# A change to a kernel

A Trainium2 kernel in raw Bass. Each change is traced through the code before it is run; then its result is given, and at the end why.

## The inputs

From the reference program:

~~~python
D_MODEL = 1024
BATCH = 1
SEQ = 256
DEPTH = 2
DN_HEADS = 8
DN_DK = 128
DN_DV = 128
DN_CONV = 4
DN_CHUNK = 64
SB_HEADS = 8
SB_DH = 64
SB_BLOCK = 128
D_FF = 3584
N_EXPERTS = 8
TOP_K = 2
MOE_BLOCK = 128
EPS = 1e-6
N_DENSE = (DEPTH + 1) // 2
N_MOE = DEPTH // 2
N_BRANCH = 2
DN_QK = DN_HEADS * DN_DK
DN_V = DN_HEADS * DN_DV
SB_W = SB_HEADS * SB_DH
_WIDTHS = (2 * DN_QK + DN_V, DN_V, DN_HEADS, DN_HEADS, SB_W, SB_W, SB_W, N_BRANCH * D_MODEL)
IN_COLS = sum(_WIDTHS)
SPLIT_AT = tuple(int(s) for s in np.cumsum(_WIDTHS)[:-1])
N_A_LAYERS = DEPTH // 2
N_B_LAYERS = DEPTH - N_A_LAYERS
D_FF_2 = 2816
RMS_EPS = 1e-6
S5_GROUP_CH = 16
S5_GROUPS = D_MODEL // S5_GROUP_CH
S5_STATE = 64
DT_MIN = 0.001
DT_MAX = 0.1
N_HEADS = 16
HEAD_DIM = D_MODEL // N_HEADS
N_KV_HEADS = 4
Q_PER_KV = N_HEADS // N_KV_HEADS
CMP_LEN = 32
CMP_STRIDE = 16
CMP_HIDDEN = 2 * HEAD_DIM
SEL_LEN = 64
SEL_TOPN = 8
WIN = 512
WIN_QB = 128
SEL_QB = 64
N_BRANCH_2 = 3
ATTN_SCALE = HEAD_DIM ** -0.5
def setup_inputs(seed=0):
    out = dict(first_inputs(seed))
    for name, value in second_inputs(seed + 1).items():
        if name != "x":
            out[name + "_2"] = value
    return out
def setup_inputs(seed=0):
    import zlib
    import numpy as np
    out = dict(_drawn_inputs(seed))
    spreads = {}
    factors = {'dn_out_norm': 4.417,
     'router_b': 4.964,
     'ffn1_norm_2': 4.886,
     'mix_norm_2': 6.028,
     'ffn2_norm_2': 5.365,
     's5_a_re_2': 64.0,
     's5_a_im_2': 2.705,
     's5_log_dt_2': 2.775,
     's5_b_re_2': 3.764,
     's5_b_im_2': 3.806,
     's5_c_re_2': 3.769,
     's5_c_im_2': 3.762,
     'kv_norm_2': 8.0,
     'k_norm_cmp_2': 36.566,
     'k_norm_slc_2': 8.0,
     'k_norm_win_2': 8.0,
     'cmp_pos_k_2': 8.0,
     'q_norm_2': 8.0,
     'cmp_pos_v_2': 8.0}
    for name, (base, spread) in spreads.items():
        noise = np.random.default_rng([zlib.crc32(name.encode()), seed]).standard_normal(out[name].shape)
        drawn = base * np.exp(spread * noise) if base else spread * noise
        out[name] = __import__('jax').numpy.asarray(drawn.astype(out[name].dtype))
    for name, factor in factors.items():
        out[name] = (out[name] * factor).astype(out[name].dtype)
    return out
~~~

## The kernel

This version passes the check below. Parts that the changes do not touch are left out, as marked.

~~~python
from contextlib import ExitStack
import concourse.bass as bass
from concourse import mybir
import numpy as np
F32 = mybir.dt.float32
U32 = mybir.dt.uint32
F32R = mybir.dt.float32r
ALU = mybir.AluOpType
ACT = mybir.ActivationFunctionType
AX = mybir.AxisListType.X
P = 128
TOK = 256
NT = TOK // P
D = 1024
KT = D // P
# ... lines 16 to 23 left out
PAIRS = 32
# ... lines 25 to 32 left out
    at, out = 0, {}
# ... lines 34 to 59 left out
UPDATED = (1, 2, 3, 4, 6, 7, 8, 10, 11)
FINAL_NORM = 4
def program(nc, A):
    ctx = ExitStack()
    with ctx:
        def sb(name, cols, dt=F32):
            return ctx.enter_context(nc.sbuf_tensor(name, [P, cols], dt))
        sems = {}
        def sem(name):
            if name not in sems:
                sems[name] = ctx.enter_context(nc.semaphore(name))
            return sems[name]
# ... lines 72 to 76 left out
        def event(name):
            for group, names in ATTENTION.items():
                if name in names:
                    return sem(group), names.index(name) + 1
        def mixer(name, l):
            for group, names in MIXER.items():
                if name in names:
                    return sem(group), l * len(names) + names.index(name) + 1
        def at(name, count, stage=0, total=None):
            return sem(name), stage * (TOTAL[name] if total is None else total) + count
# ... lines 87 to 92 left out
        WORK = 28160
        HB, FSB, FGB = WORK, WORK + 2048, WORK + 3072
        with nc.sbuf_tensor("before_gathered", [P, 8192], F32), nc.sbuf_tensor("gathered", [P, 8192], F32) as GATHERED:
            pass
        with nc.sbuf_tensor("big", [P, WORK], F32) as BIG, nc.sbuf_tensor("tail", [P, 4096], F32) as TAIL:
# ... lines 98 to 100 left out
        H = TAIL[:, 0:KT * TOK]
# ... lines 102 to 110 left out
        SM = sb("small", 1280)
        SMU = sb("small_idx", 32, U32)
        PS = ctx.enter_context(nc.psum_tensor("banks", [P, 8 * 512], F32))
        bank = [PS[:, b * 512:(b + 1) * 512] for b in range(8)]
        def view(t, off, dims, p0=0, pn=P):
            if t is BIG and off >= WORK:
                t, off = TAIL, off - WORK
            a = t if isinstance(t, bass.AP) else t[:, :]
            row = a.ap[0][0]
            return bass.AP(tensor=a.tensor, offset=a.offset + p0 * row + off, ap=[[row, pn]] + dims)
# ... lines 121 to 124 left out
        ident = con("ident")
# ... lines 126 to 131 left out
        SQ0 = HB
        EG, WT, ST = FSB, FGB, HB
        LTS, UBUF = HB, SLOT["D"]
        OD, OSB = SLOT["E"], SLOT["F"]
        ZB, VT = CONV + 2048, HB + 1024
        SP = (FSB, CONV + 5120, SBQ, SBQ + 768)
        GR, YE, YT, SELT, XW, XH, XL = 0, 2048, 4096, 6144, 16384, 22528, 23552
# ... lines 139 to 150 stand in the diff
        QB, OB, LG, PT, CPT = 0, 2048, 4096, 10240, HB
        ROW = 512
        GROUPS = 8
        SRCD, POSM, HID_A = (SRC, FSB), 384, KT2
        KCW, ROWS = 4 * NCMP, 4 * 16 - 1
# ... lines 156 to 162 left out
        def big(off, width, p0=0, pn=P):
            if off >= WORK:
                return TAIL[p0:p0 + pn, off - WORK:off - WORK + width]
            return BIG[p0:p0 + pn, off:off + width]
# ... lines 167 to 170 left out
        def half(b, t):
            return bank[b][:, t * TOK:(t + 1) * TOK]
# ... lines 173 to 241 left out
        def _(sp):
# ... lines 243 to 292 left out
            first = -(-rest // RING)
# ... lines 294 to 310 left out
        def _(pe):
# ... lines 312 to 315 left out
            def cols_unit(n, dst, kt=KT, tiles=2, src=H, rounds=0, width=TOK, src_off=0, normed=None, quarter=None):
                arrived(n, rounds)
                for t in range(tiles):
                    for k in range(kt):
                        if normed is not None and t == 0:
                            pe.wait_ge(*at("normed", k + 1, normed))
# ... lines 322 to 325 left out
                                       start=(k == 0), stop=(k == kt - 1))
                mm.then_inc(sem("unit_done"), 1)
            def norm(i, b, SQ0=SQ0):
                for t in range(KT):
                    if t % 2 == 0:
# ... lines 331 to 336 stand in the diff
                        norm(0, 7)
                    pe.wait_ge(sem("weighted"), (n + 1) * KT)
                    for t in range(2):
                        for chain in range(2):
                            mm = pe.matmul(bank[n // 2][:, 2 * (n % 2) + t:2 * (n % 2) + t + 1],
# ... lines 342 to 351 left out
            def beta_gates(l, k):
                pe.wait_ge(*at("normed", k + 1, 2 * l))
                for n in range(NT):
                    mm = pe.matmul(bank[6][:, n * 16:n * 16 + 16], H[:, k * TOK + n * P:k * TOK + (n + 1) * P],
                                   par("w_ba", 16, l * 128 + k * 16), start=(k == 0 and n == 0), stop=(k == KT - 1),
                                   skip_group_check=True)
                if k % 2:
                    mm.then_inc(sem("ba"), 1)
            def ada_later(first, count, o, col):
                pe.wait_ge(sem("ada_weighed"), (first + count) * WEIGH_OPS)
# ... lines 362 to 381 left out
            def cols_split(n, dst, room, first=None, low=HB):
                for t in range(2):
                    for k in range(KT):
                        if first is not None and t == 0 and k % 2 == 0:
                            pe.wait_ge(*at("h_low", k // 2 + 1, INPUTS[first]))
# ... lines 387 to 414 left out
            def delta(l):
# ... lines 416 to 424 left out
                for which in (1, 0):
                    for b in range(4):
# ... lines 427 to 433 left out
                        mm.then_inc(sem("kk"), 1)
# ... lines 435 to 474 left out
                def z(h):
                    p0 = 64 * (h % 2)
# ... lines 477 to 484 left out
                    pe.matmul(o[:, TOK:TOK + P], BIG[p0:p0 + 64, SBK + j + P:SBK + j + 2 * P],
                              BIG[p0:p0 + 64, SBQ + j + P:SBQ + j + 2 * P], start=True, stop=True).then_inc(sem("z_ps"), 1)
# ... lines 487 to 562 left out
            def stick(l):
                for h in range(HEADS):
                    if h % 2 == 0:
                        pe.wait_ge(*at("stick_p", h // 2 + 1, l, 4))
                    p0 = 64 * (h % 2)
# ... lines 568 to 735 left out
            def ffn_split(name, blocks, base, room):
                n, sp0, b0 = UN[name], SPLITS[name], SPLIT_BLOCKS[name]
                def step(p, i=0):
# ... lines 739 to 745 left out
                    if which < 2:
# ... lines 747 to 751 left out
                        else:
                            cols_split(n + p, lambda t: half(2 * (b % 2) + which, t), room, name if p == 0 else None)
                    else:
                        pe.wait_ge(sem("g_low"), i * 2 + (b0 + b + 1))
                        def out(o, f):
                            c = (f * KT + o) * P
                            g = (b % 2) * 512 + f * TOK
                            return product(half(4 + o // 2, o % 2), parts(w_high(room, n + p) + c, P),
                                           ring_low[r][:, c:c + P], parts(FSB + g, TOK), parts(FGB + g, TOK),
                                           p == 4 and f == 0 and o % 2 == 0, True, skip_group_check=True)
                        if p == 3 * blocks - 1:
                            if name == "ffn":
# ... lines 764 to 771 stand in the diff
                                mm = out(o, 1)
                                if o % 2 and o < KT - 1:
                                    mm.then_inc(sem("bank_out"), 1)
                        else:
                            for f in range(2):
# ... lines 777 to 798 left out
            for l in range(LAYERS):
# ... lines 800 to 812 left out
                for k in range(KT):
                    pe.wait_ge(*at("normed", k + 1, 3))
                    for n in range(NT):
                        mm = pe.matmul(bank[0][:, n * 8:n * 8 + 8], H[:, k * TOK + n * P:k * TOK + (n + 1) * P],
                                       par("router_w", 8, k * 8), start=(k == 0 and n == 0), stop=(k == KT - 1),
                                       skip_group_check=True)
# ... lines 819 to 836 left out
            for t in range(KT):
                if t % 2 == 0:
                    pe.wait_ge(*at("norm_sq", t // 2 + 1, SUMMED.index(FINAL_NORM)))
# ... lines 840 to 852 left out
            pe.wait_ge(sem("bt"), 1)
            def glu_row(k):
                pe.wait_ge(sem("y_gelu"), k + 1)
                for u in range(2):
                    n = UN["glu"] + u
                    if k == 0:
                        arrived(n)
                    for t in range(2):
                        mm = pe.matmul(half(6 + u, t), tile(n, k * 2 + t), big(YB + k * TOK, TOK), start=(k == 0 and t == 0),
                                       stop=(k == KT - 1), skip_group_check=True)
                    if k == KT - 1:
# ... lines 864 to 869 stand in the diff
                        x = 255 + n * P - 16 * c - 31
# ... lines 871 to 902 stand in the diff
            for u in range(2, 4):
                cols_unit(UN["glu"] + u, lambda t: half(u - 2, t), src=BIG, src_off=YB)
            ffn2("ffn2_0")
            norm(8, 0)
            def turn_values(t0, o):
                for n in range(NT):
                    for m in range(2):
                        mm = pe.transpose(o[:, (n * 2 + m) * P:(n * 2 + m + 1) * P], big(KV + (t0 + m) * TOK + n * P, P), ident)
                return mm
            def kv_unit(u):
                cols_unit(UN["kv"] + u, lambda t: half(u, t), normed=None if u else 8)
# ... lines 914 to 960 left out
            def qhead(h, n):
                p0 = 64 * (h % 2)
                return BIG[p0:p0 + 64, QB + (h // 2) * TOK + n * P:QB + (h // 2) * TOK + (n + 1) * P]
            def logits(i):
                g, br = i // 2, i % 2
                pe.wait_ge(sem("q_normed"), g + 1)
                for hh in range(4):
                    h = 4 * g + hh
                    p0 = 64 * (h % 2)
                    if i:
                        pe.wait_ge(sem("logits_out"), 4 * (i - 1) + hh + 1)
                    kk = KD + br * 1024 + g * TOK
# ... lines 973 to 990 left out
            def weigh_values(i, r, hh):
                g, br = i // 2, i % 2
                h = 4 * g + hh
                p0 = 64 * (h % 2)
# ... lines 995 to 997 left out
                pe.matmul(o, big(VN + br * 512 + g * 64, 64), big(pt_at(i, hh), TOK), start=(br == 0 and hh < 2), stop=False,
                          skip_group_check=True)
                mm = pe.matmul(o1, big(VN + br * 512 + 256 + g * 64, 64), big(pt_at(i, hh) + TOK, P), start=False, stop=False,
                               skip_group_check=True)
# ... lines 1002 to 1012 left out
            for n in range(NT):
                for h in range(QH):
                    g = h // 4
                    p0 = 64 * (h % 2)
# ... lines 1017 to 1040 left out
        def _(ve):
            def lk(ins):
                link(ve, "vector_step", ins)
            def tt(out, a, b, op):
                return ve.tensor_tensor(out, a, b, op)
            def norm_v(i, scale_off, shift, dst=None, split=None, room=ROOM):
                dst = H if dst is None else dst
                def h_low(c):
# ... lines 1049 to 1051 left out
                    tt(parts(HB + c * 512, 512), H[:, c * 512:(c + 1) * 512], parts(h_high(room) + c * 512, 512).bitcast(F32),
                       ALU.subtract).then_inc(sem("h_low"), 1)
                if split is not None:
                    w_low(UN[split], SPLITS[split] + 1, room)
                if i in SUMMED:
                    ve.wait_ge(*at("norm_rs", 1, SUMMED.index(i)))
                for t in range(KT):
                    w = NSC[:, t:t + 1] if scale_off is None else par(scale_off[0], 1, scale_off[1] + t)
                    ve.scalar_tensor_tensor(dst[:, t * TOK:(t + 1) * TOK], X[:, t * TOK:(t + 1) * TOK], w, RS[:, :],
                                            ALU.mult, ALU.mult).then_inc(sem("norm_scaled" if shift else "normed"), 1)
# ... lines 1062 to 1066 left out
            def raw_low(name, room, c):
                ve.wait_ge(*at("h_high", c + 1, INPUTS[name]))
                for t in (2 * c, 2 * c + 1):
# ... lines 1070 to 1072 left out
                    if t % 2 == 0:
                        ins.then_inc(sem("normed"), 2)
# ... lines 1075 to 1080 left out
            def ffn_split_v(name, blocks, base, room, beside=None):
                n, sp0, b0 = UN[name], SPLITS[name], SPLIT_BLOCKS[name]
                rows = view(RS, 0, [[0, 2], [1, TOK]])
                def step(p, i=0):
# ... lines 1085 to 1087 left out
                    if p == 0 and name in UNSCALED:
                        w_low(n + 2, sp0 + 3, room)
                        ve.wait_ge(*at("norm_rs", 1, SUMMED.index(7 if name == "ffn2_0" else 11)))
# ... lines 1091 to 1124 left out
            def slots_low(i, q):
                ve.wait_ge(sem("x_high"), i * 84 + (q + 1))
                r = (MOE + q) % RING
                tt(ring_low[r][:, :], ring[r][:, :], parts(slot_at(q), UNIT).bitcast(F32), ALU.subtract).then_inc(sem("x_low"), 1)
# ... lines 1129 to 1199 left out
                    ins.then_inc(sem("x_new"), 1)
# ... lines 1201 to 1243 left out
                        ins.then_inc(sem("x_new"), 1)
# ... lines 1245 to 1359 left out
            for l in range(LAYERS):
# ... lines 1361 to 1435 left out
                for b in range(4):
                    x = b * 512
                    ve.wait_ge(*at("gr", b + 1, l, 4))
                    tt(chains(SLOT["B"] + x, 4), view(bank[b], 0, [[P, 4], [1, P]]), view(SM, 80 + 4 * b, [[1, 4], [0, P]]),
                       ALU.subtract).then_inc(sem("gr_read"), 1)
# ... lines 1441 to 1443 left out
                tt(SM[:, 112:128], SM[:, 96:112], SM[:, 80:96], ALU.subtract).then_inc(mixer("kd_arg", l)[0], 1)
                for b in range(4):
                    ve.wait_ge(*at("kk", b + 1, l, 8))
# ... lines 1447 to 1457 left out
                for s in range(6):
                    for q in range(4):
                        ve.wait_ge(*at("level_p", 4 * s + q + 1, l, 24))
                        inverse = big(SLOT["E" if s < 5 else "F"] + q * 512, 512)
                        tt(inverse, inverse, bank[6 + q % 2][:, :], ALU.subtract).then_inc(sem("level_t"), 1)
# ... lines 1463 to 1529 left out
                def sum_low(name, source):
                    for b in range(4):
                        ve.wait_ge(*at("h_high", b + 1, INPUTS[name]))
                        tt(parts(SUM_LOW + b * 512, 512), big(source + b * 512, 512),
                           parts(h_high(ROOM_UP) + b * 512, 512).bitcast(F32), ALU.subtract).then_inc(sem("h_low"), 1)
# ... lines 1535 to 1537 left out
                for c in range(4):
                    ve.wait_ge(*at("h_high", c // 2 * 2 + 2, INPUTS[f"osb{l}"]))
                    tt(parts(OSB + c * TOK, TOK), half(2 + c // 2, c % 2), parts(OSB_HIGH + c * TOK, TOK).bitcast(F32), ALU.subtract)                        .then_inc(sem("h_low"), 1)
# ... lines 1541 to 1555 left out
                for t in range(KT):
# ... lines 1557 to 1561 left out
                    if t % 2:
                        ins.then_inc(sem("x_new"), 1)
# ... lines 1564 to 1566 left out
                if l == 0:
                    ffn_split_v("ffn", BLK1, 0, ROOM, weigh_beside)
                    mod_later(2, bank[1][:, 0:24], 40, 24)
                    for t in range(KT):
# ... lines 1571 to 1573 left out
                        if t % 2:
                            ins.then_inc(sem("x_new"), 1)
# ... lines 1576 to 1581 left out
                tt(view(SM, 48, [[1, 2]]), view(SM, 17, [[8, 2]]), view(SM, 16, [[8, 2]]), ALU.subtract).then_inc(sem("route_arg"), 1)
# ... lines 1583 to 1628 left out
            def ffn2(name, l, last=False):
# ... lines 1630 to 1636 left out
                elif name in UNSCALED:
# ... lines 1638 to 1642 left out
                done_blocks += BLK2
                for b in range(4):
                    x_ready(b, name, BLK2, 1 + ("ffn1_0", "ffn2_0", "ffn1_1", "ffn2_1").index(name))
                    ve.scalar_tensor_tensor(X[:, b * 512:(b + 1) * 512], bank[4 + b][:, :], 0.5, X[:, b * 512:(b + 1) * 512],
                                            ALU.mult, ALU.add).then_inc(sem("result" if last else "x_new"), 1)
# ... lines 1648 to 1656 stand in the diff
                    lk(tt(table(TS, n), table(TS, 0), cw, ALU.mult))
                if 1 in phases:
                    lk(tt(t1, table(TS, 0), sw, ALU.mult))
                    lk(tt(table(TC, n), table(TC, n), t1, ALU.subtract))
                if 2 in phases:
                    lk(tt(t1, table(TC, 0), sw, ALU.mult))
# ... lines 1663 to 1680 stand in the diff
                    if p == 8:
                        ve.wait_ge(sem("final_rs"), 1)
                    t = p - 8
                    ve.scalar_tensor_tensor(X[:, t * TOK:(t + 1) * TOK], X[:, t * TOK:(t + 1) * TOK], par("final_norm", 1, t), LNB[:, :],
                                            ALU.mult, ALU.mult).then_inc(sem("normed"), 1)
                if p > 3:
                    s5_tables(p)
                    return
# ... lines 1689 to 1694 stand in the diff
                def bc(off):
                    return view(SM, off, [[1, 32], [0, 16]], p0, 64)
                def dst(off):
                    return view(BIG, off + 16 * g, [[32, 32], [1, 16]], p0, 64)
                tmp = [view(BIG, S5TMP + i * 512, [[16, 32], [1, 16]], p0, 64) for i in range(2)]
                zro, zio = 768 + 96, 768 + 128
                if p % 2 == 0:
                    tt(dst(BBX), src(0), bc(zro), ALU.mult)
                    tt(tmp[0], src(1), bc(zio), ALU.mult)
                    tt(dst(BBX + 1024), src(1), bc(zro), ALU.mult)
                    lk(tt(tmp[1], src(0), bc(zio), ALU.mult))
                    tt(dst(BBX), dst(BBX), tmp[0], ALU.subtract)
                    lk(tt(dst(BBX + 1024), dst(BBX + 1024), tmp[1], ALU.add))
                else:
# ... lines 1709 to 1754 stand in the diff
            lk(ve.tensor_copy(BIG[0:QH, BTAB + 127:BTAB + 383], bank[2][0:QH, 0:256]))
            ve.nop().then_inc(event("bias_tab")[0], 1)
            for n in range(NT):
                tt(view(BIG, CB + n * QH * NCMP, [[NCMP, QH], [1, NCMP]]), view(bank[3], n * QH * NCMP, [[1, QH], [QH, NCMP]]),
                   view(CON, CC["cmp_add"] + n * NCMP, [[0, QH], [1, NCMP]]), ALU.add)
            w_low(UN["ffn2_0"], SPLITS["ffn2_0"] + 1, ROOM2["ffn2_0"])
            for b in range(4):
                ve.wait_ge(sem("glu_sig"), b + 1)
                lk(tt(big(SLOT["D"] + b * 512, 512), big(SLOT["D"] + b * 512, 512), big(YB + b * 512, 512), ALU.mult))
                tt(X[:, b * 512:(b + 1) * 512], X[:, b * 512:(b + 1) * 512], big(SLOT["D"] + b * 512, 512), ALU.add)\
                    .then_inc(sem("x_new"), 1)
# ... lines 1766 to 1898 left out
            ve.nop().then_inc(event("cmp_arg")[0], 1)
            for i in range(GROUPS):
                if i + 2 < GROUPS:
                    logits_out(i + 2)
                if i == 0:
# ... lines 1904 to 1912 left out
                    ve.nop().then_inc(event("cmp_p")[0], 1)
# ... lines 1914 to 1919 left out
            for b in range(4):
                ve.wait_ge(sem("unit_done"), UN["w_o"] + b + 1)
                tt(X[:, b * 512:(b + 1) * 512], X[:, b * 512:(b + 1) * 512], bank[b][:, :], ALU.add).then_inc(sem("x_new"), 1)
# ... lines 1923 to 1929 left out
        def _(se):
            act = se.activation
            def lk(ins):
                link(se, "scalar_step", ins)
            def w_hi(n, room, i=0, done=1):
                se.wait_ge(sem(f"loaded{n % RING}"), i * 16 + 16 * (n // RING + 1))
                se.wait_ge(sem("unit_done"), i * RING + (n - done))
                act(parts(w_high(room, n), UNIT), ring[n % RING][:, :], ACT.Copy).then_inc(sem("w_high"), 1)
            def ffn_split_s(name, blocks, base, room):
                n, b0 = UN[name], SPLIT_BLOCKS[name]
                def step(p, i=0):
# ... lines 1941 to 1952 left out
                    if which == 1:
                        se.wait_ge(sem("gated"), i * 2 + (base + b + 1))
                        act(parts(FSB + g, 512), FG[:, g:g + 512], ACT.Copy).then_inc(sem("g_high"), 1)
# ... lines 1956 to 1964 left out
            def norm_raw(i, name, room):
                if name != "ffn2_0":
                    w_hi(UN[name], room)
                for c in range(4):
                    se.wait_ge(*at("x_new", c + 1, UPDATED.index(i)))
# ... lines 1970 to 1977 left out
                se.wait_ge(*at("norm_sum", 1, SUMMED.index(i)))
# ... lines 1979 to 2007 left out
                            bias=MOD[:, l * 48 + part * 8 + t:l * 48 + part * 8 + t + 1]).then_inc(sem("normed"), 1)
# ... lines 2009 to 2036 left out
            def slots_expert_s(i, e):
                units = 3 * BLK1 * EXPERTS
                for b in range(BLK1):
# ... lines 2040 to 2046 left out
                    act(turned(FSB, b), bank[6 + b % 2][:, 0:TOK], ACT.Copy).then_inc(sem("x_turned_high"), 1)
# ... lines 2048 to 2100 left out
            se.nop().then_inc(sem("evac"), 6)
            norms = 0
            for l in range(LAYERS):
# ... lines 2104 to 2106 left out
                def evacuate(p, dst):
# ... lines 2108 to 2111 left out
                    act(dst, bank[u % RING][:, :], ACT.Copy).then_inc(sem("evac"), 1)
# ... lines 2113 to 2129 left out
                for p in range(12, PROJECTIONS):
# ... lines 2131 to 2133 left out
                    if l and p == 13:
# ... lines 2135 to 2138 left out
                        se.nop().then_inc(sem("s5_trig"), 1)
# ... lines 2140 to 2160 left out
                se.nop().then_inc(mixer("decay_exp", l)[0], 1)
                for b in range(4):
                    se.wait_ge(*at("kk", 5 + b, l, 8))
                    act(big(SLOT["A"] + b * 512, 512), bank[b][:, :], ACT.Copy).then_inc(sem("qk_out"), 1)
                for b in range(4):
                    se.wait_ge(*at("lt", b + 1, l, 4))
                    act(big(SLOT["C"] + b * 512, 512), bank[4 + b][:, :], ACT.Copy).then_inc(sem("lt_out"), 1)
                for s in range(6):
                    for q in range(4):
                        se.wait_ge(*at("level_u", 4 * s + q + 1, l, 24))
                        act(big(UBUF + q * 512, 512), bank[q][:, :], ACT.Copy).then_inc(sem("level_uc"), 1)
                        se.wait_ge(*at("level_turned", 4 * s + q + 1, l, 24))
                        act(big(SLOT["F"] + q * 512, 512), bank[4 + q % 2][:, :], ACT.Copy).then_inc(sem("level_f"), 1)
# ... lines 2174 to 2192 left out
                act(big(WT + 512, 512), bank[3][:, :], ACT.Copy, scale=-1.0).then_inc(mixer("w_neg", l)[0], 1)
# ... lines 2194 to 2210 left out
                def sum_high(b, source):
                    act(parts(h_high(ROOM_UP) + b * 512, 512), big(source + b * 512, 512), ACT.Copy).then_inc(sem("h_high"), 1)
# ... lines 2213 to 2219 left out
                for c in range(4):
                    act(parts(OSB_HIGH + c * TOK, TOK), half(2 + c // 2, c % 2), ACT.Copy).then_inc(sem("h_high"), 1)
# ... lines 2222 to 2234 left out
                for b in range(4):
# ... lines 2236 to 2239 left out
                    act(parts(HN_HIGH + b * 512, 512), bank[4 + b][:, :], ACT.Copy).then_inc(sem("hn_high"), 1)
# ... lines 2241 to 2256 left out
                done_blocks += BLK2
            ffn2("ffn1_0")
            norms += 1
            norm_s(norms)
            norms += 1
# ... lines 2262 to 2273 stand in the diff
            s5_gelu(KT - 2)
            s5_gelu(KT - 1)
            se.preload_act_table_set("sigmoid_and_others")
            for u in range(4):
                if u == 3:
                    w_hi(UN["ffn2_0"], ROOM2["ffn2_0"])
                se.wait_ge(sem("unit_done"), UN["glu"] + u + 1)
# ... lines 2281 to 2299 left out
            act(big(HID_A, 256, 0, ROWS), bank[6][0:ROWS, 0:256], ACT.Gelu_apprx_tanh).then_inc(event("hid")[0], 1)
# ... lines 2301 to 2308 left out
            def exps(i):
# ... lines 2310 to 2317 left out
                se.nop().then_inc(sem("row_exp"), 1)
# ... lines 2319 to 2345 left out
        def _(po):
            def lk(ins):
                link(po, "pool_step", ins)
# ... lines 2349 to 2351 left out
            po.memset(EPSB[:, 1:2], float(-0.5 * np.log(P))).then_inc(sem("eps_set"), 1)
            def ada_load(n):
                s, w, _ = ada_slot(n)
                po.dma_start(w, A["wall"][FIRST + n]).then_inc(sem(f"ada_loaded{s}"), 16)
            for n in range(MIX_UNITS):
                if n < 2:
                    po.wait_ge(sem("unit_done"), FIRST)
                else:
                    po.wait_ge(sem("ada_weighed"), (n if n > 9 else n - 1) * WEIGH_OPS)
                ada_load(n)
            for l in range(LAYERS):
                for s in range(6):
                    for q in range(4):
                        if s:
                            po.wait_ge(*at("level_u", 4 * (s - 1) + q + 1, l, 24))
                        else:
                            po.wait_ge(*at("lt_out", q + 1, l, 4))
                        po.tensor_tensor(view(BIG, LTS + q * 512, [[P, 4], [1, P]]), view(BIG, SLOT["C"] + q * 512, [[P, 4], [1, P]]),
                                         view(CON, CC["level"] + (s + 1) * P, [[0, 4], [1, P]]), ALU.mult).then_inc(sem("level_mask"), 1)
                if l == 0:
                    for n in range(MIX_UNITS, LATER):
                        if n < MIX_UNITS + 4:
                            po.wait_ge(*at("x_new", 4, UPDATED.index(1)))
                        else:
                            po.wait_ge(sem("ada_weighed"), (n - 3) * WEIGH_OPS)
                        ada_load(n)
            po.wait_ge(*at("x_new", 4, UPDATED.index(FINAL_NORM)))
            for i, name in enumerate(("b_re", "b_im", "c_re", "c_im")):
# ... lines 2380 to 2385 stand in the diff
            po.wait_ge(*event("k_normed"))
            for br, t0 in enumerate((4, 8)):
                for g in range(4):
                    s0 = 64 * (g % 2)
                    for d0 in (0, 64):
                        po.dma_start(BIG[d0:d0 + 64, KD + br * 1024 + g * TOK:KD + br * 1024 + (g + 1) * TOK],
                                     BIG[s0:s0 + 64, KV + (t0 + g // 2) * TOK:KV + (t0 + g // 2 + 1) * TOK]).then_inc(sem("k_dup"), 16)
def laid_out(inputs):
# ... lines 2394 to 2407 left out
    at = 0
# ... lines 2409 to 2481 left out
    def first(w):
# ... lines 2483 to 2536 left out
~~~

## The check

Each version is built for the chip and then run in the instruction-level simulator with its race detector on. The run must end, and the outputs must be finite and agree with the reference within bounds. A version can fail by a data race, a semaphore race, a deadlock, NaN or inf, wrong values, a read of memory that it has not written, or a refusal by the build. The simulator fills memory that was never written with NaN and refuses most reads of bytes that still belong to an earlier tile. The race detector takes semaphore waits and drains, with what follows from them, as order. Queue order serves between TensorE's matmuls and transposes, except in the row-tile case below; on another engine it does not order a compute instruction's write after an earlier compute instruction's read, whatever the distance. It also counts as data races, when nothing orders them, two engines on one PSUM bank and 32-partition quadrant, reads included; two matmuls from different row tiles of one tiling mode into one bank and quadrant; and two Pool instructions in which different Q7 cores both read or both write the same 16 partitions, the cores being counted from each operand's start partition. A wait on an engine's compute instruction covers its earlier compute instructions. Most reads of SBUF or PSUM bytes last written under another tensor's name are refused, padding included.

## Change 1, to the kernel above

~~~diff
--- before.py
+++ after.py
@@ -139,12 +139,15 @@
         GD, HN_HIGH, HN_LOW, SEL, SELG, SLOTS = YE, YT, YE, 24576, FSB, 26624
         ACC = 0
         FIRST_IS, SECOND_IS, GATE, MASK, PLACE, COUNT, SLOT_GATE = 56, 72, 88, 104, 128, 144, 146
-        TC, TS, S5P, BBX, BBT, CX, PT1 = 0, 8192, 16384, 18432, 20480, 22528, 25600
-        S5RAW, S5TMP = TC + 6144, TS + 6144
-        VR, VI, YR, YI, YB = 25600, 26624, BBX, BBX + 1024, S5P
-        D_DIAG, MAG = 27648, 256
+        PAIRS = TOK // 2
+        TC, TS, CX, CL, BBX, S5P, LBX, BBT, PT1 = 0, 4096, 8192, 11264, 14336, 16384, 18432, 20480, 25600
+        S5RAW, S5TMP = BBT + 2048, BBT + 4096
+        VR, VI, YR, YI, YB = 24576, 25088, 25600, 26112, S5P
+        CB_DIAG, D_DIAG, MAG = 26624, 27648, 256
+        LAM_RE, LAM_IM, MAG2 = 768, 800, 832
         def rot(k):
-            return (TC + (k - 1) * 1024, TS + (k - 1) * 1024, FSB, FGB) if k else (YB, YB + 1024, FSB, FGB)
+            at_c = (TC + (k - 1) * 512, TS + (k - 1) * 512) if k else (YB + 1024, YB + 1536)
+            return at_c + (FSB, FSB + 512)
         KV, W1, SRC, KSQ, KRS, KT2 = 0, 3072, 11264, 13824, 14848, 15872
         KD, VN, BTAB, CB, BT, CP = 16896, 18944, 19968, 20352, 20832, 24928
         GT, KC, VC = 27700, 27800, 27864
@@ -331,6 +334,10 @@
                         pe.wait_ge(*at("norm_sq", t // 2 + 1, SUMMED.index(i)))
                     mm = pe.matmul(half(b, 0), ones, big(SQ0 + t * TOK, TOK), start=(t == 0), stop=(t == KT - 1))
                 mm.then_inc(sem("norm_sum"), 1)
+            def turn_matrices(k, o):
+                for q, area in enumerate((BBX, BBX + 1024, LBX, LBX + 1024)):
+                    mm = pe.transpose(o[:, q * P:(q + 1) * P], big(area + k * P, P), ident)
+                return mm
             def ada():
                 for n in range(FIRST):
                     if n == 2:
@@ -764,8 +771,8 @@
                                 ada_later(MIX_UNITS, 12, bank[1], 0)
                             if name == "ffn1_0":
                                 pe.wait_ge(sem("bb"), 1)
-                                for c in range(2 * KT):
-                                    turned_b = pe.transpose(bank[c // 4][:, (c % 4) * P:(c % 4 + 1) * P], big(BBX + c * P, P), ident)
+                                for c in range(4):
+                                    turned_b = turn_matrices(c, bank[c])
                                 turned_b.then_inc(sem("bt_ps"), 1)
                             for o in range(KT):
                                 out(o, 0)
@@ -864,6 +871,7 @@
                         mm.then_inc(sem("unit_done"), 1)
             def bias_tables():
                 pe.wait_ge(sem("bu_read"), KT)
+                pe.wait_ge(sem("bt"), 5)
                 pe.matmul(bank[2][0:QH, 0:256], par("rel_bias", 16, pn=32), con("onehot", 256, 255, pn=32), start=True, stop=True)
                 for n in range(NT):
                     for c in range(NCMP):
@@ -871,32 +879,60 @@
                         mm = pe.matmul(bank[3][:, (n * NCMP + c) * QH:(n * NCMP + c + 1) * QH], con("onehot", P, x, pn=32),
                                        par("rel_bias", 16, pn=32), start=True, stop=True)
                 mm.then_inc(event("bias_ps")[0], 1)
-            for k in range(KT + 2):
-                if k < KT:
-                    pe.wait_ge(*at("normed", k + 1, 6))
-                    if k:
-                        pe.wait_ge(sem("bu_read"), k)
-                    for i in range(2):
+            def every_other(k, odd, p0=0, pn=P):
+                return view(BIG, HB + k * TOK + odd, [[2, PAIRS]], p0, pn)
+            def pair_inputs(k):
+                pe.wait_ge(*at("normed", k + 1, 6))
+                if k:
+                    pe.wait_ge(sem("bu_read"), k)
+                if k > 3:
+                    pe.wait_ge(sem("bt"), k - 2)
+                for q in range(2):
+                    for odd in range(2):
                         for j in range(4):
-                            mm = pe.matmul(half(j, i), BIG[32 * j:32 * j + 32, BBT + i * 1024 + k * P:BBT + i * 1024 + (k + 1) * P],
-                                           H[32 * j:32 * j + 32, k * TOK:(k + 1) * TOK], start=True, stop=True)
-                    mm.then_inc(sem("bu"), 1)
+                            c = BBT + k * 512 + (1 - odd) * 256 + q * P
+                            mm = pe.matmul(bank[q][:, j * PAIRS:(j + 1) * PAIRS], BIG[32 * j:32 * j + 32, c:c + P],
+                                           every_other(k, odd, 32 * j, 32), start=(odd == 0 and j == 0), stop=(odd == 1),
+                                           skip_group_check=True)
+                mm.then_inc(sem("bu"), 1)
+            def pair_outputs(k):
+                o = bank[4 + k % 2]
+                pe.wait_ge(sem("rotated"), k + 1)
                 if k > 1:
-                    kk = k - 2
-                    pe.wait_ge(sem("rotated"), kk + 1)
-                    if kk > 1:
-                        pe.wait_ge(sem("y_gelu"), kk - 1)
-                    pe.wait_ge(sem("s5_scalar"), 2 * kk + 2)
-                    pe.matmul(bank[4 + kk % 2][:, 0:TOK], big(D_DIAG + kk % 4 * P, P), H[:, kk * TOK:(kk + 1) * TOK],
-                              start=True, stop=False, skip_group_check=True)
-                    for j in range(4):
-                        pr = 4 * kk + j
-                        for q, c in enumerate((0, 2, 2, 1)):
-                            mm = pe.matmul(bank[4 + kk % 2][32 * j:32 * j + 32, 0:TOK], big(CX + c * 1024 + pr * 32, 32),
-                                           big(rot(kk)[q] + j * TOK, TOK), start=False, stop=(q == 3), skip_group_check=True)
-                    mm.then_inc(sem("y_ps"), 1)
-                    if kk:
-                        glu_row(kk - 1)
+                    pe.wait_ge(sem("y_gelu"), k - 1)
+                pe.wait_ge(sem("s5_scalar"), 2 * k + 2)
+                pe.wait_ge(sem("bt"), 2 + min(k, 3))
+                pe.matmul(o[:, 0:TOK], big(D_DIAG + k % 4 * P, P), view(BIG, HB + k * TOK, [[1, 2], [2, PAIRS]]),
+                          start=True, stop=False, skip_group_check=True)
+                pe.matmul(o[:, 0:PAIRS], big(CB_DIAG + k * P, P), every_other(k, 0), start=False, stop=False, skip_group_check=True)
+                for q, c in enumerate((0, 2, 2, 1)):
+                    for odd in range(2):
+                        for j in range(4):
+                            pr = 4 * k + j
+                            n = PAIRS if odd else PAIRS - 1
+                            mm = pe.matmul(o[32 * j:32 * j + 32, TOK - n:TOK] if odd else o[32 * j:32 * j + 32, 1:PAIRS],
+                                           big((CX if odd else CL) + c * 1024 + pr * 32, 32),
+                                           big(rot(k)[q] + j * PAIRS, n), start=False, stop=(q == 3), skip_group_check=True)
+                mm.then_inc(sem("y_ps"), 1)
+            def more_matrices(k):
+                if k:
+                    pe.wait_ge(sem("bt"), k + 1)
+                turn_matrices(k + 4, bank[2])
+                for i, kk in enumerate((k, k + 4)):
+                    for q in range(2):
+                        mm = pe.matmul(bank[3][:, i * P:(i + 1) * P], big(BBX + q * 1024 + kk * P, P), big(CX + q * 2048 + kk * P, P),
+                                       start=(q == 0), stop=(q == 1))
+                mm.then_inc(sem("bt_ps"), 1)
+            pair_inputs(0)
+            for k in range(KT + 1):
+                if k:
+                    pair_outputs(k - 1)
+                if k + 1 < KT:
+                    pair_inputs(k + 1)
+                if k < 4:
+                    more_matrices(k)
+                if k > 1:
+                    glu_row(k - 2)
                 if k == KT:
                     bias_tables()
             glu_row(KT - 1)
@@ -1648,9 +1684,9 @@
             def s5_double(k, pairs, first=0, phases=(0, 1, 2)):
                 n = 2 ** k
                 def table(area, c):
-                    return view(BIG, area + first * TOK + c, [[TOK, pairs], [1, n]])
-                cw = view(SM, 512 + 32 * k + first, [[1, pairs], [0, n]])
-                sw = view(SM, 256 + 32 * k + first, [[1, pairs], [0, n]])
+                    return view(BIG, area + first * PAIRS + c, [[PAIRS, pairs], [1, n]])
+                cw = view(SM, 512 + 32 * (k + 1) + first, [[1, pairs], [0, n]])
+                sw = view(SM, 256 + 32 * (k + 1) + first, [[1, pairs], [0, n]])
                 t1 = view(BIG, PT1, [[n, pairs], [1, n]])
                 if 0 in phases:
                     tt(table(TC, n), table(TC, 0), cw, ALU.mult)
@@ -1663,18 +1699,45 @@
                     lk(tt(table(TS, n), table(TS, n), t1, ALU.add))
             def s5_tables(p):
                 if p == 4:
-                    ve.memset(view(BIG, TC, [[TOK, 32], [1, 1]]), 1.0)
-                    lk(ve.memset(view(BIG, TS, [[TOK, 32], [1, 1]]), 0.0))
+                    ve.memset(view(BIG, TC, [[PAIRS, 32], [1, 1]]), 1.0)
+                    lk(ve.memset(view(BIG, TS, [[PAIRS, 32], [1, 1]]), 0.0))
                     for k in range(2):
                         s5_double(k, 32)
                 elif p < 8:
                     s5_double(p - 3, 32)
-                elif p < 29:
+                elif p < 17:
                     for part in (2 * p - 16, 2 * p - 15):
                         piece, phase = divmod(part, 3)
-                        k = 5 if piece < 2 else 6 if piece < 6 else 7
+                        k = 5 if piece < 2 else 6
                         pairs = 512 >> k
-                        s5_double(k, pairs, (piece - (0, 2, 6)[k - 5]) * pairs, (phase,))
+                        s5_double(k, pairs, (piece - (0, 2)[k - 5]) * pairs, (phase,))
+                elif p < 23:
+                    stepped(p - 17)
+            def stepped(i):
+                lre, lim = (view(SM, c, [[1, 32], [0, 32]]) for c in (LAM_RE, LAM_IM))
+                bre, bim, lbre, lbim = (view(BIG, c, [[32, 32], [1, 32]]) for c in (BBX, BBX + 1024, LBX, LBX + 1024))
+                c0, c2, l0, l1, l2 = (view(BIG, c, [[32, 32], [1, 32]]) for c in (CX, CX + 2048, CL, CL + 1024, CL + 2048))
+                t = view(BIG, S5TMP, [[32, 32], [1, 32]])
+                if i == 0:
+                    lk(tt(t, bim, lim, ALU.mult))
+                    lk(tt(lbre, bre, lre, ALU.mult))
+                elif i == 1:
+                    lk(tt(lbre, lbre, t, ALU.subtract))
+                    lk(tt(t, bre, lim, ALU.mult))
+                elif i == 2:
+                    lk(tt(lbim, bim, lre, ALU.mult))
+                    lk(tt(lbim, lbim, t, ALU.add))
+                    ve.nop().then_inc(sem("bb"), 1)
+                elif i == 3:
+                    lk(tt(t, c2, lim, ALU.mult))
+                    lk(tt(l0, c0, lre, ALU.mult))
+                elif i == 4:
+                    lk(tt(l0, l0, t, ALU.add))
+                    lk(tt(t, c0, lim, ALU.mult))
+                    lk(ve.tensor_scalar(l1, l0, -1.0, None, ALU.mult))
+                else:
+                    lk(tt(l2, c2, lre, ALU.mult))
+                    lk(tt(l2, l2, t, ALU.subtract))
             def s5_matrices(p):
                 g = p // 2
                 if 8 <= p < 16:
@@ -1689,6 +1752,9 @@
                 if p == 0:
                     ve.wait_ge(sem("s5_here"), 64)
                     ve.wait_ge(sem("s5_zero"), 2)
+                    tt(SM[:, LAM_RE:LAM_RE + 32], SM[:, 192:224], SM[:, 512:544], ALU.mult)
+                    tt(SM[:, LAM_IM:LAM_IM + 32], SM[:, 192:224], SM[:, 256:288], ALU.mult)
+                    tt(SM[:, MAG2:MAG2 + 32], SM[:, 192:224], SM[:, 192:224], ALU.mult)
                 p0 = 64 * g
                 def src(i):
                     return view(BIG, S5RAW + i * 512, [[16, 32], [1, 16]], p0, 64)
@@ -1709,46 +1775,39 @@
                     ve.tensor_copy(dst(CX), src(2))
                     ve.tensor_scalar(dst(CX + 1024), src(2), -1.0, None, ALU.mult)
                     lk(ve.tensor_scalar(dst(CX + 2048), src(3), -1.0, None, ALU.mult))
-                if p == 3:
-                    ve.nop().then_inc(sem("bb"), 1)
             ffn2("ffn1_0", 0)
             ve.wait_ge(sem("bt_ps"), 1)
             for b in range(4):
                 ins = ve.tensor_copy(big(BBT + b * 512, 512), bank[b][:, :])
             lk(ins)
             ve.nop().then_inc(sem("bt"), 1)
-            lk(ve.memset(view(SM, MAG, [[TOK, 4], [1, 1]]), 0.0))
+            lk(ve.memset(view(SM, MAG, [[PAIRS, 4], [1, 1]]), 0.0))
             norm_v(norms, ("mix_norm", 0), False)
             norms += 1
             for k in range(KT):
                 ve.wait_ge(sem("bu"), k + 1)
-                a, b = (YR, YI) if k < 3 else rot(k - 2)[:2]
-                if 0 < k < 3:
-                    ve.wait_ge(sem("rotated"), k)
-                if k >= 3:
-                    ve.wait_ge(sem("y_ps"), k - 1)
+                if k:
                     ve.wait_ge(sem("scanned"), k)
-                both = view(PS, 0, [[TOK, 2], [512, 4], [1, TOK]])
-                c, s = (view(BIG, area + k * 1024, [[0, 2], [TOK, 4], [1, TOK]]) for area in (TC, TS))
-                tt(view(BIG, VR, [[1024, 2], [TOK, 4], [1, TOK]]), both, c, ALU.mult)
-                tt(view(BIG, a, [[b - a, 2], [TOK, 4], [1, TOK]]), both, s, ALU.mult).then_inc(sem("bu_read"), 1)
+                both = view(PS, 0, [[512, 2], [1, 512]])
+                c, s = (view(BIG, area + k * 512, [[0, 2], [1, 512]]) for area in (TC, TS))
+                tt(view(BIG, VR, [[512, 2], [1, 512]]), both, c, ALU.mult)
+                tt(view(BIG, FGB, [[512, 2], [1, 512]]), both, s, ALU.mult).then_inc(sem("bu_read"), 1)
                 ve.wait_ge(sem("bu_read"), k + 1)
-                tt(big(VR, 1024), big(VR, 1024), big(b, 1024), ALU.add)
-                lk(tt(big(VI, 1024), big(VI, 1024), big(a, 1024), ALU.subtract))
-                if k >= 3:
+                tt(big(VR, 512), big(VR, 512), big(FGB + 512, 512), ALU.add)
+                lk(tt(big(VI, 512), big(VI, 512), big(FGB, 512), ALU.subtract))
+                if k:
                     ve.wait_ge(sem("rotated"), k)
                 ve.wait_ge(sem("s5_scalar"), 2 * k + 1)
-                ve.tensor_tensor_scan(big(YR, 1024), SM[:, MAG:MAG + 1024], big(VR, 1024), 0.0, ALU.mult, ALU.add)
-                ve.tensor_tensor_scan(big(YI, 1024), SM[:, MAG:MAG + 1024], big(VI, 1024), 0.0, ALU.mult, ALU.add)\
+                ve.tensor_tensor_scan(big(YR, 512), SM[:, MAG:MAG + 512], big(VR, 512), 0.0, ALU.mult, ALU.add)
+                ve.tensor_tensor_scan(big(YI, 512), SM[:, MAG:MAG + 512], big(VI, 512), 0.0, ALU.mult, ALU.add)\
                     .then_inc(sem("scanned"), 1)
                 ve.wait_ge(sem("scanned"), k + 1)
-                c, s = (view(BIG, area + k * 1024, [[0, 2], [1, 1024]]) for area in (TC, TS))
-                y = view(BIG, YR, [[1024, 2], [1, 1024]])
+                y = view(BIG, YR, [[512, 2], [1, 512]])
                 to = rot(k)
-                tt(view(BIG, to[0], [[to[1] - to[0], 2], [1, 1024]]), c, y, ALU.mult)
+                tt(view(BIG, to[0], [[to[1] - to[0], 2], [1, 512]]), c, y, ALU.mult)
                 if k:
                     ve.wait_ge(sem("y_ps"), k)
-                tt(view(BIG, to[2], [[1024, 2], [1, 1024]]), s, y, ALU.mult).then_inc(sem("rotated"), 1)
+                tt(view(BIG, FSB, [[512, 2], [1, 512]]), s, y, ALU.mult).then_inc(sem("rotated"), 1)
             ve.wait_ge(sem("rotated"), KT)
             ve.wait_ge(*event("bias_ps"))
             lk(ve.memset(BIG[0:QH, BTAB:BTAB + 384], NEG))
@@ -2262,12 +2321,22 @@
             se.wait_ge(sem("bt"), 1)
             def s5_gelu(k):
                 se.wait_ge(sem("y_ps"), k + 1)
-                act(big(YB + k * TOK, TOK), bank[4 + k % 2][:, 0:TOK], ACT.Gelu_apprx_tanh).then_inc(sem("y_gelu"), 1)
+                act(view(BIG, YB + k * TOK, [[1, 2], [2, PAIRS]]), view(bank[4 + k % 2], 0, [[PAIRS, 2], [1, PAIRS]]),
+                    ACT.Gelu_apprx_tanh).then_inc(sem("y_gelu"), 1)
             for k in range(KT):
                 if k:
                     se.wait_ge(sem("scanned"), k)
-                act(view(SM, MAG + 1, [[TOK, 4], [1, TOK - 1]]), view(SM, 192 + 4 * k, [[1, 4], [0, TOK - 1]]), ACT.Copy)\
+                act(view(SM, MAG + 1, [[PAIRS, 4], [1, PAIRS - 1]]), view(SM, MAG2 + 4 * k, [[1, 4], [0, PAIRS - 1]]), ACT.Copy)\
                     .then_inc(sem("s5_scalar"), 1)
+                if k < 4:
+                    se.wait_ge(sem("bt_ps"), k + 2)
+                    if k == 0:
+                        se.wait_ge(sem("s5_zero"), 3)
+                    act(big(BBT + (k + 4) * 512, 512), bank[2][:, :], ACT.Copy)
+                    for j in range(4):
+                        ins = act(view(BIG, CB_DIAG + k * P + 32 * j, [[4 * P, 2], [1, 32]], 32 * j, 32),
+                                  view(bank[3], 32 * j, [[P, 2], [1, 32]], 32 * j, 32), ACT.Copy)
+                    ins.then_inc(sem("bt"), 1)
                 if k > 1:
                     s5_gelu(k - 2)
                 act(big(D_DIAG + k % 4 * P, P), ident, ACT.Copy, scale=par("s5_d", 1, k)).then_inc(sem("s5_scalar"), 1)
@@ -2380,6 +2449,8 @@
                 po.dma_start(big(S5RAW + i * 512, 512), A[name]).then_inc(sem("s5_here"), 16)
             po.memset(big(BBX, 2048), 0.0).then_inc(sem("s5_zero"), 1)
             po.memset(big(CX, 3072), 0.0).then_inc(sem("s5_zero"), 1)
+            po.wait_ge(*at("x_new", 4, UPDATED.index(6)))
+            po.memset(big(CB_DIAG, 1024), 0.0).then_inc(sem("s5_zero"), 1)
             po.wait_ge(sem("y_gelu"), KT)
             for i, name in enumerate(("w1_k", "w1_v")):
                 po.dma_start(big(W1 + i * 4096, 4096), A[name]).then_inc(sem("w1_here"), 16)
~~~

### Trace

Step 1. The hunks, in order.
- Offsets: `PAIRS = TOK // 2` = 128 inside `program`; TS, CX, CL, BBX, LBX, S5RAW, S5TMP, VR to YI and CB_DIAG are placed anew; LAM_RE, LAM_IM and MAG2 sit at SM 768, 800 and 832; `rot` moves.
- PE: `turn_matrices` transposes four blocks into one bank; the last ffn1_0 step fills banks 0 to 3.
- PE: `bias_tables` waits `bt` 5; `pair_inputs` (banks 0, 1), `pair_outputs` (banks 4, 5) and `more_matrices` (banks 2, 3) replace the old loop.
- DVE: `s5_double` steps by two tokens; `stepped` fills LBX and CL and increments `bb`; LAM and MAG2 are computed at p 0; the scan works on 512 columns.
- ACT: the gelu writes interleaved tokens; MAG comes from MAG2; BBT and CB_DIAG copies increment `bt`.
- Pool: a memset of CB_DIAG, with `s5_zero` reaching 3.

Step 2. Does the layout overlap itself? TC 0..4096, TS ..8192, CX ..11264, CL ..14336, BBX ..16384, S5P ..18432, LBX ..20480, BBT ..24576, VR/VI ..25600, YR/YI ..26624, CB_DIAG ..27648, D_DIAG ..28160 = WORK. S5RAW 22528..24576 lies in the upper BBT, which ACT writes only after `bt_ps` 2. S5TMP 24576..25600 and PT1 25600..26112 (32·16, 16·32 or 8·64 = 512 columns) become VR and YR after linked DVE steps. The areas are disjoint where live at once. The rooms of the split weights stand in unprinted lines.

Step 3. SM: the deepest doubling has k = 6 and reads 512 + 32·7 = 736..768, so LAM_RE at 768 is clear of it; MAG2 ends at 864, where `zro` begins. MAG is 256..768, written after `bt` 1, when the sine and cosine columns have been read. What hidden lines kept at 768..864 before is not printed.

Step 4. `bb`: `stepped(2)` runs at p = 19 of 33 steps (2816 / 256 = 11 blocks, three each). PE waits for it at p = 32. By then `lbre` and `lbim` are written whole, 32 by 32 columns on all partitions, with links between. No unwritten byte of LBX is transposed.

Step 5. Can the new `bt`/`bt_ps` handshake lock? `bt_ps` 1 comes from ffn1_0, and `bt` 1 from DVE. PE runs inputs(0), inputs(1), more(0): `bt_ps` 2. ACT at k = 0 increments `s5_scalar` to 1, waits `bt_ps` 2 and `s5_zero` 3, gives `bt` 2, then `s5_scalar` 2. outputs(0) wants `rotated` 1, `s5_scalar` 2, `bt` 2: all present.
Middle trip, PE k = 3: outputs(2) wants `y_gelu` 1 and `bt` 4, given by ACT at k = 2, which waits `bt_ps` 4 from more(2), issued earlier. more(3) wants `bt` 4 and gives `bt_ps` 5; ACT at k = 3 gives `bt` 5, and outputs(3) takes it. Last trip: outputs(7), glu_row(6), `bias_tables` with `bt` 5 met. No cycle appears.

Step 6. Banks 2 and 3: DVE's copies into BBT precede `bt` 1, which PE waits for before the loop; each later `more_matrices(k)` waits `bt` k+1, so ACT has read both banks. The final reuse, in `bias_tables`, is closed by `bt` 5, which PE has already waited for in `pair_outputs`.

Step 7. Banks 0 and 1 need care about who writes them. The removed code wrote `half(j, i)` from `BIG[32 * j:32 * j + 32, ...]`: row group j had bank j to itself. The new code is
`mm = pe.matmul(bank[q][:, j * PAIRS:(j + 1) * PAIRS], BIG[32 * j:32 * j + 32, c:c + P],` with moving operand `every_other(k, odd, 32 * j, 32)`.
First trip, k = 0, q = 0, odd = 0:
- j = 0: operands on partitions 0..31, row tile 0, output bank 0, columns 0..127, partitions 0..127.
- j = 1: operands on 32..63, row tile 32, output bank 0, columns 128..255, partitions 0..127.
- j = 2 and j = 3: row tiles 64 and 96, the same bank 0, columns 256..511.
Each output has M = 128, so each of the four touches all four quadrants of bank 0. Is there an order between them? No wait, no drain and no increment stands inside the j, odd and q loops; the only increment is `mm.then_inc(sem("bu"), 1)` after all sixteen.

Step 8. Could queue order close it? The check excepts row tiles from TensorE queue order and names two matmuls from different row tiles of one tiling mode into one bank and quadrant as a race. The Trainium skill's page on PSUM agrees: different row tiles may not access one bank at the same time, and software must order them; disjoint columns do not help, because the hazard is per bank × quadrant. All four matmuls share one mode, 32 rows by 128 columns. The TensorE page also says matmuls in distinct row groups run concurrently, about 4 ns apart in start. The race is therefore real and met at the first `pair_inputs(0)`, on every schedule.

Step 9. The same loop leans on order for accumulation: only `odd == 0 and j == 0` has `start`, clearing the bank for the other row tiles. That is a second consequence of the same missing order; with in-order execution the values would come out right (clear bits overwrite, then odd = 1 adds).

Step 10. `pair_outputs`: K is 128 throughout (`big(...)` spans all partitions), and outputs land on partitions 32j, so these are column tiles in one row group; different column tiles may share a bank over disjoint partitions. `D_DIAG` starts the bank and the rest accumulate; widths are 127 at columns 1..127 and 128 at 128..255. This place is sound.

Step 11. DVE loop: VR is rewritten after `scanned` k, FGB was read before that scan, rot(k) is written after `scanned` k+1, which covers the earlier table reads, and FSB is rewritten after `y_ps` k. ACT's gelu into YB + 1024 occurs at k = 4, after PE has read rot(0). CB_DIAG is memset after ffn1_0's `x_new`, and ACT waits `s5_zero` 3. Nothing else is unordered here.

Step 12. Weighing: the handshakes, layout and operands hold as far as the printed lines show, and no printed operand looks illegal to the build. The certain fault is in `pair_inputs`, where row tiles 0, 32, 64 and 96 write bank 0 (then bank 1) in all quadrants with nothing between them. The forecast is a data race on PSUM, reported at the first pair of those matmuls.

Verdict before the run: it fails with a data race (chance of passing: 4 in 100).

### Result

The version failed with a data race.

~~~text
PsumBankConflict: PSUM bank conflict (core 0): PE WRITE(banks) and the earlier PE WRITE(banks) both use PSUM bank 0, partitions 0-31, and nothing orders them: the earlier instruction is PE instruction #13064 and engine PE is only synchronized with PE instructions through #13063. PSUM collision: two Tensor Engine matmuls from different row tiles (stationary operands at SBUF partitions 0 and 32, tiling mode 32x128) write the same PSUM bank quadrant (partitions 0-127 and 0-127) without ordering. The PE array runs different row tiles of one tiling mode concurrently; on trn2 this is NRT error 1004 (PSUM_COLLISION) at 4 or more fp32 columns per matmul and silently wrong sums at 1-2 columns.
Prior Instruction I-15541 :  PE Matmult wait:S[normed]>=49 out=[dt.float32@banks_set:[[4096, 128], [1, 128]]] in=[dt.float32@tail_set:[[4096, 32], [2, 128]], dt.float32@big_set+20736:[[28160, 32], [1, 128]]] start_tensor_calc=True stop_tensor_calc=False tile_size=(32, 128) tile_position=(0, 0) 
Current Instruction I-15542 :  PE Matmult out=[dt.float32@banks_set+128:[[4096, 128], [1, 128]]] in=[dt.float32@tail_set+131072:[[4096, 32], [2, 128]], dt.float32@big_set+921856:[[28160, 32], [1, 128]]] start_tensor_calc=False stop_tensor_calc=False tile_size=(32, 128) tile_position=(32, 0) 
~~~

## Trying a fix

Step 7 found this fault. I-15541 and I-15542 are the `j` = 0 and `j` = 1 matmuls of `pair_inputs(0)`: row tiles 0 and 32, mode 32x128, bank 0. The repair can wait between tiles; `bu` can count them, since the build has no spare semaphore.

~~~diff
--- before.py
+++ after.py
@@ -888,7 +888,10 @@
                 if k > 3:
                     pe.wait_ge(sem("bt"), k - 2)
-                for q in range(2):
-                    for odd in range(2):
-                        for j in range(4):
+                for j in range(4):
+                    if j:
+                        mm.then_inc(sem("bu"), 1)
+                        pe.wait_ge(sem("bu"), 4 * k + j)
+                    for q in range(2):
+                        for odd in range(2):
                             c = BBT + k * 512 + (1 - odd) * 256 + q * P
                             mm = pe.matmul(bank[q][:, j * PAIRS:(j + 1) * PAIRS], BIG[32 * j:32 * j + 32, c:c + P],
@@ -1786,5 +1789,5 @@
             norms += 1
             for k in range(KT):
-                ve.wait_ge(sem("bu"), k + 1)
+                ve.wait_ge(sem("bu"), 4 * (k + 1))
                 if k:
                     ve.wait_ge(sem("scanned"), k)
~~~

Each row tile now finishes both banks before the next begins. `bu` rises by four per call: PE waits for `4 * k + j`, DVE for `4 * (k + 1)`, and `bu_read` holds the next call until DVE has read. The first tile alone clears the banks; later tiles overwrite clear columns, then add. No semaphore is added. The main risk is a fault that the first one hid, likely in unprinted uses of the moved areas; an unprinted wait on `bu` is unlikely. Chance of passing: 68 in 100.

The patched version passed the check.

The run confirms that the waits between row tiles are enough for the check, which then found no second fault; the patched version was not run on a chip. The patch cures the fault and keeps the two-bank layout. It gives up the overlap of the four row tiles within one `pair_inputs` call. That "the build has no spare semaphore" rests on no printed line, and that no unprinted line waits on `bu` was a guess.

## Why change 1 failed

The deciding rule is in the check and on the Trainium skill's page on PSUM: matmuls from different row tiles of one tiling mode may not write one bank and quadrant without an order between them, and disjoint columns do not help.

In the kernel before the change, `half(j, i)` gave row tile j its own bank j, so no order between the tiles was needed.

A chip would be harmed too: the message and the PSUM page give error 1004 at four or more fp32 columns, and here there are 128.

The trace in hindsight. Steps 7 and 8 decided it, and both hold.

Step 9's further point, one `start` clearing each bank for the other row tiles, remains in the patched version. It is sound there, because every later tile waits until the first has finished.

Step 10 called the matmuls of `pair_outputs` column tiles "in one row group". With K = 128 each of them spans all four 32-row groups, so they share one row tile; its finding that the place is sound stands.

Steps 2 and 3 left the rooms and SM columns 768 to 864 to unprinted lines. Step 11 took norm 6's `x_new` to be ffn1_0's, which no printed line states outright. The patched version leaves these places unchanged and passed, so the check found no fault in them.

To carry over. When a change regroups matmuls whose operands start at different 32-partition offsets, check that no two row tiles of one tiling mode write the same PSUM bank and quadrant without a wait or an explicit drain between them, because disjoint columns and TensorE queue order do not protect them.
